# A change to a kernel

A Trainium2 kernel in raw Bass. Each change is traced through the code before it is run; then its result is given, and at the end why.

## The inputs

From the reference program:

~~~python
D_MODEL = 1024
BATCH = 1
SEQ = 1024
DEPTH = 1
CTX_LEN = 256
GRID_W = 64
GLA_HEADS = 4
GLA_DK = 128
GLA_DV = 256
GLA_KW = GLA_HEADS * GLA_DK
GLA_VW = GLA_HEADS * GLA_DV
GATE_RANK = 16
GATE_NORM = 16.0
CHUNK = 64
ROPE_BASE = 10000.0
POOL_WINDOWS = (2, 4, 8, 16)
POOL_GROUPS = 4
POOL_W = D_MODEL
POOL_GW = POOL_W // POOL_GROUPS
EPS = 1e-6
IN_SPLITS = (GLA_KW, GLA_KW, GLA_VW, GLA_VW, GATE_RANK, GATE_RANK, POOL_W, POOL_W, D_MODEL, D_MODEL)
D_IN = 2 * GLA_KW + 2 * GLA_VW + 2 * GATE_RANK + 2 * POOL_W + 2 * D_MODEL
HEAD_DIM = 64
N_HEADS = D_MODEL // HEAD_DIM
N_FOX_HEADS = N_HEADS // 2
N_SB_HEADS = N_HEADS - N_FOX_HEADS
FOX_WIDTH = N_FOX_HEADS * HEAD_DIM
SB_WIDTH = N_SB_HEADS * HEAD_DIM
MIX_WIDTH = FOX_WIDTH + SB_WIDTH
IN_COLS = 3 * FOX_WIDTH + N_FOX_HEADS + 3 * SB_WIDTH
D_FF = ((8 * D_MODEL // 3 + 127) // 128) * 128
CONV_WIDTH = 3
BLOCK_Q = 128
_drawn_inputs = setup_inputs
def setup_inputs(seed=0):
    out = dict(first_inputs(seed))
    for name, value in second_inputs(seed + 1).items():
        if name != "x":
            out[name + "_2"] = value
    return out
def setup_inputs(seed=0):
    import zlib
    import numpy as np
    out = dict(_drawn_inputs(seed))
    spreads = {}
    factors = {'b_mod': 3.776, 'conv_b_2': 5.013}
    for name, (base, spread) in spreads.items():
        noise = np.random.default_rng([zlib.crc32(name.encode()), seed]).standard_normal(out[name].shape)
        drawn = base * np.exp(spread * noise) if base else spread * noise
        out[name] = __import__('jax').numpy.asarray(drawn.astype(out[name].dtype))
    for name, factor in factors.items():
        out[name] = (out[name] * factor).astype(out[name].dtype)
    return out
~~~

## The kernel

This version passes the check below. Parts that the changes do not touch are left out, as marked.

~~~python
import numpy as np
import concourse.bass as bass
from concourse import mybir
F32 = mybir.dt.float32
F32R = mybir.dt.float32r
BF16 = mybir.dt.bfloat16
U8 = mybir.dt.uint8
U16 = mybir.dt.uint16
ALU = mybir.AluOpType
ACT = mybir.ActivationFunctionType
AX = mybir.AxisListType
P = 128
D = 1024
KT = D // P
T = 1024
TT = T // P
TC = 256
NB = 512
EPS = 1e-6
HEADS, DK, DV = 4, 128, 256
# ... lines 21 to 24 left out
POOL_WINDOWS = (2, 4, 8, 16)
LEVELS = (64, 32, 16, 8, 4, 2, 1)
# ... lines 27 to 37 left out
DFF = 2816
FT = DFF // P
R0 = dict(c=0, cc=8, ng=16, bm=24, bgf=48, bgb=52, gg=56, ps=58, ag=66, fg=74, sg=78, fn=82, fin=90, f1=98)
# ... lines 41 to 64 left out
J_ATT = J_FL + 1
# ... lines 66 to 68 left out
FFN_GROUPS = ((0, 8), (8, 8), (16, 6))
class Steps:
# ... lines 71 to 76 left out
    def mark(self, engine, name, ins, turn=None):
        ins.then_inc(self.sems[engine], 1)
        self.n[engine] += 1
        key = (engine, name) if turn is None else (engine, name, turn)
        assert key not in self.at, key
        self.at[key] = (self.n[engine], self.loop.get(engine))
        return ins
    def value(self, engine, name, turn=None):
# ... lines 85 to 88 left out
        if (engine, name) not in table:
# ... lines 90 to 94 left out
        before, per = self.known.get(loop, (0, 1))
        return before + (n - before) + turn * per
    def wait(self, eng, engine, name, turn=None):
        if type(turn) is int and turn < 0:
            return
        eng.wait_ge(self.sems[engine], self.value(engine, name, turn))
    def wait_last(self, eng, engine, names, turn=None):
        self.wait(eng, engine, max(names, key=lambda name: self.value(engine, name, 0)), turn)
    def settle(self, engine, eng):
        eng.sem_inc(self.settled[engine], 1)
        self.n[engine, "settled"] += 1
    def enter(self, engine, name):
        self.loop[engine] = ("loop", engine, name)
        self.before = self.n[engine]
        self.before_settled = self.n[engine, "settled"]
    def leave(self, engine, turns):
        per = self.n[engine] - self.before
        self.at[self.loop[engine]] = (self.before, per)
        self.n[engine] += (turns - 1) * per
        self.n[engine, "settled"] += (turns - 1) * (self.n[engine, "settled"] - self.before_settled)
        self.loop[engine] = None
def program(nc, a, out, known):
    base = (nc.sbuf_base + 511) // 512 * 512
    KB = 1024
    END = 229344 - base
    def sb(name, off, shape, dt=F32):
        return nc.alloc_sbuf_tensor_at(name, shape, dt, offset=base + off)[tuple(slice(None) for _ in shape)]
    H = [sb("H_hi", 0, [P, KT, T], F32R), sb("H_lo", 32 * KB, [P, KT, T], F32R)]
    w_raw = sb("w_raw", 64 * KB, [P, 2, KT, P])
    w_hi = sb("w_hi", 72 * KB, [P, 2, KT, P], F32R)
    w_lo = sb("w_lo", 80 * KB, [P, 2, KT, P], F32R)
    w_third = [sb("w_third_hi", 64 * KB, [P, KT, P], F32R), sb("w_third_lo", 68 * KB, [P, KT, P], F32R)]
    C0 = 88 * KB
    par = sb("par", C0, [P, R0_ROWS + R1_ROWS + R2_ROWS])
    ident = sb("ident", C0 + 1152, [P, P])
    ones = sb("ones", C0 + 1664, [P, P])
# ... lines 131 to 136 left out
    epsc = sb("epsc", C0 + 4128, [P, 1])
    gains = sb("gains", C0 + 4160, [P, KT])
    W0 = C0 + 4608
    def col(name, i=0):
        return par[:, R0[name] + i:R0[name] + i + 1]
    def conv_col(which, i):
        o = R0_ROWS + which * (2 * FT) + i
        return par[:, bass.ds(o, 1)]
    G = [nc.alloc_psum_tensor(f"G{s}", [P, 2 * NB], F32)[:, :] for s in range(2)]
    S2 = nc.alloc_psum_tensor("S2", [P, 2 * NB], F32)[:, :]
    U2 = nc.alloc_psum_tensor("U2", [P, 2 * NB], F32)[:, :]
    U = [U2[:, 0:NB], U2[:, NB:2 * NB]]
# ... lines 149 to 154 left out
    sem = nc.alloc_semaphore
    w_landed = [sem("w_landed0"), sem("w_landed1")]
    w_hi_made, w_ready, gemm_done = sem("w_hi_made"), sem("w_ready"), sem("gemm_done")
    S = Steps(known)
    S.start(nc, ("pe", "act", "dve", "pool"))
    engines = {"pe": nc.tensor, "act": nc.scalar, "dve": nc.vector, "pool": nc.gpsimd}
    def passes(slot, mov, tiles, dst, n_cols=T, late=None):
        return products((w_hi[:, slot], w_lo[:, slot]), mov, tiles, dst, n_cols, late)
    def products(weights, mov, tiles, dst, n_cols, late=None):
        (whi, wlo), (hi, lo) = weights, mov
        halves = [(n, min(NB, n_cols - n * NB)) for n in range((n_cols + NB - 1) // NB)]
# ... lines 166 to 174 left out
    def gemm(j, slot, mov, freed=None, n_cols=T, kt=KT, pair=None, late=None):
        pe = nc.tensor
        pe.wait_ge(w_ready, j + 1)
        if freed:
            S.wait(pe, *freed)
        passes(slot, mov, range(kt), G[slot] if pair is None else pair, n_cols, late).then_inc(gemm_done, 1)
    def load_w(j, slot, src, kt=KT, first=False):
# ... lines 182 to 184 left out
    def split_hi(eng, j, slot, landed, kt=KT, first=False):
# ... lines 186 to 192 left out
    def split_lo(j, slot, kt=KT):
# ... lines 194 to 196 left out
    def split(j, slot, landed, kt=KT):
# ... lines 198 to 201 left out
    def settle(eng, turn=None):
        S.settle({nc.scalar: "act", nc.vector: "dve"}[eng], eng)
# ... lines 204 to 237 left out
    rstd = take("x_rstd", [P, TT])
# ... lines 239 to 274 left out
    SLOTS = len(pre_w)
    ALL_PRE = PRE_JOBS + [("lr", 0)]
# ... lines 277 to 288 left out
    def pre_load(j):
        src, kt = pre_src(*ALL_PRE[j])
# ... lines 291 to 294 left out
    def pre_hi(eng, j):
        kt = pre_src(*ALL_PRE[j])[1]
        hi, raw = pre_w[j % SLOTS][0][:, 0:kt, :], pre_raw[j % SLOTS][:, 0:kt, :]
# ... lines 298 to 302 left out
    def pre_lo(j):
        kt = pre_src(*ALL_PRE[j])[1]
        (hi, lo), raw = (t[:, 0:kt, :] for t in pre_w[j % SLOTS]), pre_raw[j % SLOTS][:, 0:kt, :]
# ... lines 306 to 311 left out
    def pre_gemm(j):
# ... lines 313 to 318 left out
        mov = hc if kind == "ctx" else d_mov if kind == "p" else H
# ... lines 320 to 330 left out
    with nc.Block() as block:
# ... lines 332 to 487 left out
        def _(act):
# ... lines 489 to 491 left out
            def square(k):
# ... lines 493 to 620 left out
        def _(v):
            def do(name, ins):
                S.mark("dve", name, ins)
                S.wait(v, "dve", name)
            def modulation(q):
                S.wait(v, "pe", ("modulation turned", q))
                ms = slice(4 * q, 4 * q + 4)
                bias = par[:, R0["bm"] + 4 * q:R0["bm"] + 4 * q + 4]
# ... lines 629 to 709 left out
            def states(d):
                if d == 0:
                    S.wait(v, "act", "ctx totals")
                for h in range(HEADS):
                    S.wait(v, "pe", ("ctx updates", d, h))
                    far, near = (0, 1) if d == 0 else (1, 0)
# ... lines 716 to 720 left out
            def pool_windows(t):
                g, m, half = t // 2, t % 2, POOL_WINDOWS[t // 2] // 2
# ... lines 723 to 783 left out
        PAIRS = len(LEVELS) + 2
# ... lines 785 to 794 left out
        def row(d, k):
# ... lines 796 to 835 left out
        def _(pe):
# ... lines 837 to 845 left out
            def job(h, i):
                freed = {0: ("act", "gate evac 2", h - 1), 1: ("act", "gate evac 3", h - 1) if h else ("act", "lr"), 2: ("act", "raw k", h),
# ... lines 848 to 1224 left out
        A = [take("A_hi", [P, KT, T], F32R), take("A_lo", [P, KT, T], F32R)]
        X2 = take("x2", [P, KT, T])
        gs, bs = take("tiles_in", [P, 2, T]), take("tiles_made", [P, 2, T])
        a_landed, x2_stored = sem("a_landed"), sem("x2_stored")
        gs_landed = [sem("gs_landed0"), sem("gs_landed1")]
        def tile2(t, k):
            return t[:, bass.ds(k, 1), :].rearrange("p k t -> p (k t)")
        BRANCHES = (("brb", J_BRB, a["w_branch_b"], H), ("bra", J_BRA, a["w_branch_a"], A), ("out", J_OUT, a["w_out"], H))
        def load_pair(j0, w, i, kt=KT):
            for m in range(2):
                load_w(j0 + 2 * i + m, (j0 + m) % 2, slab(w, 2 * i + m), kt)
        def loads_of_8(j0, w, kt=KT, first=0):
            with nc.sync.Fori(first, KT // 2) as i:
                load_pair(j0, w, i, kt)
        def split_pair(j0, i, kt=KT):
            for m in range(2):
                split(j0 + 2 * i + m, (j0 + m) % 2, i + ((j0 + m) // 2 + 1), kt)
        def splits_of(j0, pairs=KT // 2, kt=KT, first=0):
            with nc.gpsimd.Fori(first, pairs) as i:
                split_pair(j0, i, kt)
        def low_parts(j0, first, pairs, kt=KT):
            with nc.gpsimd.Fori(first, pairs) as i:
                for m in range(2):
                    split_lo(j0 + 2 * i + m, (j0 + m) % 2, kt)
        def products_of_8(name, j0, mov, kt=KT, late=None, freed=None):
            for m in range(2):
                gemm(j0 + m, (j0 + m) % 2, mov, freed[m] if freed else None, kt=kt, late=late)
            S.enter("pe", name)
            with nc.tensor.Fori(1, KT // 2) as i:
                for m in range(2):
                    gemm(j0 + 2 * i + m, (j0 + m) % 2, mov, ("dve", f"{name} job {m}", i - 1), kt=kt)
            S.leave("pe", KT // 2)
# ... lines 1257 to 1297 left out
        def _(sp):
            load_pair(J_BRB, a["w_branch_b"], 0)
            sp.wait_ge(gemm_done, J_BRB)
            for k in range(KT):
                sp.dma_start(H[1][:, k, :].bitcast(F32), b_d[k]).then_inc(b_landed[k], 16)
# ... lines 1303 to 1323 left out
        def _(act):
            S.enter("act", "brb")
            with act.Fori(0, KT // 2) as i:
                for m in range(2):
                    k = 2 * i + m
                    S.wait(act, "dve", f"brb job {m}", i - 1)
                    act.dma_start(gs[:, m, :], row(sgb_d, k)).then_inc(gs_landed[m], 16)
                    act.dma_start(tile2(A[1], k).bitcast(F32), row(a_d, k)).then_inc(a_landed, 16)
# ... lines 1332 to 1337 left out
            with act.Fori(0, KT // 2) as i:
                for m in range(2):
                    S.wait(act, "dve", f"mix {m}", i - 1)
                    act.dma_start(gs[:, m, :], row(sga_d, 2 * i + m)).then_inc(gs_landed[m], 16)
# ... lines 1342 to 1346 left out
            for k in range(KT):
                S.wait(act, "dve", "out job", k - 2)
                act.dma_start(gs[:, k % 2, :], a["xT"][k]).then_inc(gs_landed[k % 2], 16)
                S.wait(act, "dve", "out job", k)
                act.dma_start(x2_d[k], X2[:, k, :]).then_inc(x2_stored, 16)
# ... lines 1352 to 1355 left out
        def _(v):
            def do(name, ins):
                S.mark("dve", name, ins)
                return name
# ... lines 1360 to 1362 left out
            with v.Fori(0, KT // 2) as i:
                for m in range(2):
                    k = 2 * i + m
                    S.wait(v, "act", f"a hi {m}", i)
                    do(f"a lo {m}", v.tensor_tensor(tile2(A[1], k), tile2(A[1], k).bitcast(F32), tile2(A[0], k).bitcast(F32), ALU.subtract))
                    v.wait_ge(gemm_done, J_BRB + k + 1)
# ... lines 1369 to 1373 left out
            with v.Fori(0, KT // 2) as i:
                for m in range(2):
                    k = 2 * i + m
                    v.wait_ge(gemm_done, J_BRA + k + 1)
# ... lines 1378 to 1382 left out
                    S.wait(v, "act", f"mix hi {m}", i)
# ... lines 1384 to 1387 left out
            for k in range(KT):
                v.wait_ge(gemm_done, J_OUT + k + 1)
                v.wait_ge(gs_landed[k % 2], 16 * (k // 2) + 16 * (KT + 1))
                S.mark("dve", "out job", v.scalar_tensor_tensor(X2[:, k, :], G[(J_OUT + k) % 2], mod[:, 16 + k, 0:1], gs[:, k % 2, :], ALU.mult, ALU.add), k)
                end = k == KT - 1
                S.wait(v, "act", "out square", k)
                S.mark("dve", "out sum", v.tensor_tensor(bs[:, 0, :] if end else S2, S2, bs[:, 0, :], ALU.add), k)
                S.wait(v, "act", "out scaled square", k)
                S.mark("dve", "out scaled sum", v.tensor_tensor(bs[:, 1, :] if end else U2, U2, bs[:, 1, :], ALU.add), k)
                S.wait(v, "act", "out hi", k)
# ... lines 1398 to 1400 left out
        ROUNDS = 2 * HEADS
# ... lines 1402 to 1425 left out
        ssp = take("square_sums", [P, ROUNDS, TT])
        ss = take("heads_rstd", [P, 2, TT])
        w_in2 = a["w_in_2"]
        o_stored, o_landed = [sem(f"heads_out_stored{k}") for k in range(KT)], [sem(f"heads_out_landed{k}") for k in range(KT)]
        nf_stored, nf_landed, out_stored = sem("forget_sums_stored"), [sem("forget_sums_landed0"), sem("forget_sums_landed1")], [sem("out_stored0"), sem("out_stored1")]
        x2_landed = sem("x2_landed")
# ... lines 1432 to 1468 left out
        for half in range(2):
# ... lines 1470 to 1487 left out
        def _(sp):
# ... lines 1489 to 1492 left out
            sp.wait_ge(gemm_done, J_OUT2)
            for k in EARLY_TILES:
                sp.wait_ge(o_stored[k], 16)
                sp.dma_start(A[1][:, k, :].bitcast(F32), o_d[k]).then_inc(o_landed[k], 16)
            S.wait(sp, "pe", "values", ROUND_GROUPS * (ROUNDS - 1) - 1)
            for k in range(KT):
                sp.dma_start(X2[:, k, :], x2_d[k]).then_inc(x2_landed, 16)
            loads_of_8(J_OUT2, a["w_out_2"], first=1)
        @block.gpsimd
        def _(g):
            for j in (J_FL, J_ATT, J_ATT + 1):
                split(j, j % 2, j // 2 + 1)
            for j in range(J_ATT + 2, J_OUT2 + 2):
                S.wait(g, "act", "w high", j)
                g.tensor_tensor(w_lo[:, j % 2], w_raw[:, j % 2], w_hi[:, j % 2].bitcast(F32), ALU.subtract).then_inc(w_ready, 1)
# ... lines 1508 to 1510 left out
        def _(pe):
            FL_FIRST = 5
            pe.wait_ge(w_ready, J_FL + 1)
            S.wait(pe, "dve", "out job", KT - 2)
            S.wait(pe, "dve", "out lo", FL_FIRST - 1)
            def forget_logits(tiles):
                for t in tiles:
                    if t == KT - 1:
                        S.wait(pe, "dve", "out lo", KT - 1)
# ... lines 1520 to 1531 left out
            S.wait(pe, "dve", "out lo", KT - 2)
            forget_logits(range(FL_FIRST, KT)).then_inc(gemm_done, 1)
# ... lines 1534 to 1536 left out
            def piece(q, p):
                h, part = divmod(p, 3)
                j, half = J_ATT + 3 * q + h // 2, h % 2
                bank = FIRST_BANKS[h] if q == 0 else J
                if part == 0:
                    if half == 0:
                        pe.wait_ge(w_ready, j + 1)
# ... lines 1544 to 1553 left out
                elif part == 2:
                    mm.then_inc(gemm_done, 1)
            def scores(g):
# ... lines 1557 to 1561 left out
                elif tile_of(g - 2)[0] == "f":
                    S.wait(pe, "dve", "first", g - 2)
# ... lines 1564 to 1574 left out
            def turned(g):
                S.wait(pe, "act" if tile_of(g)[0] == "f" else "dve", "made", g)
                for c, b0, n in GROUP_AT[g]:
                    S.wait(pe, *U_FREE[U_AT["p", c] - 2])
                    bank = bank_of_u(("p", c))
                    for b in range(n):
                        mm = pe.transpose(bank[:, b * P:(b + 1) * P], pr[g % 2][:, (b0 + b) * P:(b0 + b + 1) * P], ident)
                    S.mark("pe", "turned", mm, c)
# ... lines 1583 to 1597 left out
            def v_turned(r):
                for half in range(2):
                    S.wait(pe, "dve", "evac", 6 * r + 4 + half)
# ... lines 1601 to 1636 left out
            def early(k):
                pe.wait_ge(w_ready, J_OUT2 + k + 1)
                if k == 0:
                    for t in EARLY_TILES:
                        S.wait(pe, "dve", "heads lo", t)
                    S.wait(pe, "dve", "first", STEPS - 1)
# ... lines 1643 to 1647 left out
            def late(k, tiles, first, last):
# ... lines 1649 to 1657 left out
            S.wait(pe, "dve", "sb diagonals")
            S.mark("pe", "sb spread", over_features(halves_of(S2), bs[:, 0, :]))
            S.wait(pe, "dve", "heads lo", LATE)
            late(0, [LATE], False, True).then_inc(gemm_done, 1)
# ... lines 1662 to 1664 left out
            for k in range(1, KT):
                early(k)
                S.wait(pe, "dve", "out2 late", k - 1)
                late(k, range(HEADS), True, True).then_inc(gemm_done, 1)
        @block.scalar
        def _(act):
            S.wait(act, "pe", "out summed")
# ... lines 1672 to 1689 left out
            def w_high(j):
                act.wait_ge(w_landed[j % 2], 16 * (j // 2 + 1 - J_GLA // 2))
                act.wait_ge(gemm_done, j - 1)
# ... lines 1693 to 1706 left out
            def v_copied(r):
                v = SETS[r % 2][3]
                S.wait(act, "pe", "values", ROUND_GROUPS * (r - 1) - 1)
                for half in range(2):
                    S.wait(act, "pe", "v turned", 2 * r + half)
                    S.mark("act", "v copied", act.activation(v[:, 4 * half:4 * half + 4, :], blocks_of(bank_of_u(("v", 2 * r + half)), 4), ACT.Copy), 2 * r + half)
            def probs_copied(g):
                for c, _, n in GROUP_AT[g]:
                    S.wait(act, "pe", "turned", c)
                    S.wait(act, "pe", "values", c - 2)
                    S.mark("act", "p copied", act.activation(pT[c % 2][:, 0:n, :], blocks_of(bank_of_u(("p", c)), n), ACT.Copy), c)
            def not_taken(g):
                w = (g % TT + 1) * P
                S.wait(act, "pe", "z", g)
                S.wait(act, "dve", "first", g - 2)
                S.mark("act", "not", act.activation(nots[g % 2][:, 0:w], Z[g % 2][:, 0:w], ACT.Sigmoid, scale=-1.0), g)
            def taken(g):
                w = (g % TT + 1) * P
                S.wait(act, "pe", "turned", last_group(g - 2))
                S.mark("act", "taken", act.activation(pr[g % 2][:, 0:w], Z[g % 2][:, 0:w], ACT.Sigmoid), g)
            def probs(g):
                p = pr[g % 2][:, 0:(g % TT + 1) * P]
                S.wait(act, "dve", "first", g)
                n = g % TILES
                S.mark("act", "made", act.activation(p, p, ACT.Exp, scale=-1.0, bias=mn[:, g % 2, :], accum_out=rs[:, n:n + 1]), g)
            def squares(r, part):
                S.wait(act, "dve", "out", 4 * r + 3)
                for t in range(4 * part, 4 * part + 4):
                    if (r, t) != (0, 0):
                        S.wait(act, "act", "square", TT * r + t - 1)
                    S.mark("act", "square", act.activation(dump, ON[:, t, :], ACT.Square, accum_out=ssp[:, r, t:t + 1]), TT * r + t)
            def outT(r):
# ... lines 1739 to 1741 left out
                for half in range(2):
                    S.wait(act, "pe", "out turned", 2 * r + half)
# ... lines 1744 to 1746 left out
            for s in range(-TILES - SHIFT, STEPS + 1):
# ... lines 1748 to 1772 left out
                if 0 <= s < STEPS:
                    if X[r % 2] == "s" and m == 4:
                        if r == 0:
                            act.wait_ge(nf_stored, 16)
                        S.wait(act, "dve", "first", s - m - TT - 1)
                        act.dma_start(fsum[0], nf_d[r:r + 1, :].to_broadcast([P, T])).then_inc(nf_landed[0], 16)
                    if X[r % 2] == "f" and m == 1:
                        S.wait(act, "dve", "first", s - m - 1)
                        act.dma_start(fsum[1], nf_d[r:r + 1, :].to_broadcast([P, T])).then_inc(nf_landed[1], 16)
                    if r and m in (2, 3):
                        if m == 2:
                            outT(r - 1)
                            for half in range(2):
                                S.wait(act, "act", "outT", 2 * r - 2 + half)
# ... lines 1787 to 1797 left out
            S.wait(act, "dve", "heads squares")
            S.mark("act", "heads root", act.activation(ss, ss, ACT.Sqrt, scale=2.0 / D, bias=epsc))
            S.wait(act, "pe", "sb spread")
# ... lines 1801 to 1803 left out
            for k in range(KT):
                S.wait(act, "dve", "out2 job", k)
                S.wait(act, "dve", "out2 sum", k - 1)
# ... lines 1807 to 1809 left out
        def _(v):
            def do(name, ins, turn=None):
                S.mark("dve", name, ins, turn)
                return name
# ... lines 1814 to 1832 left out
            v.wait_ge(gemm_done, J_FL + 1)
# ... lines 1834 to 1841 left out
            def evac(q, h):
                m, half = divmod(h, 2)
                if m == 0:
                    S.wait(v, "pe", "v turned", 2 * q - 1)
# ... lines 1846 to 1851 left out
                if half == 0:
                    S.wait(v, "pe", "half", 6 * q + h)
                else:
                    v.wait_ge(gemm_done, J_ATT + 3 * q + m + 1)
# ... lines 1856 to 1872 left out
            def chain(g):
# ... lines 1874 to 1876 left out
                if x == "f":
# ... lines 1878 to 1880 left out
                    S.wait(v, "pe", "turned", last_group(g - 2))
                    S.wait(v, "pe", "z", g)
                    do("first", v.tensor_tensor_reduce(out=p, in0=fsum[hh][:, 0:w], in1=Z[g % 2][:, 0:w], scale=1.0, scalar=1e30,
                                                       op0=ALU.add, op1=ALU.min, accum_out=mn[:, g % 2, :]), g)
# ... lines 1885 to 1889 left out
                    do("first", v.tensor_tensor_scan(left[:, T - w:T][:, ::-1], n_[:, 0:w][:, ::-1], n_[:, 0:w], 1.0, ALU.mult, ALU.bypass), g)
# ... lines 1891 to 1893 left out
            def out_of(g4):
# ... lines 1895 to 1897 left out
                if g4 % 4 == 0 and r:
                    S.wait(v, "pe", "out turned", 2 * r - 1)
                    S.wait(v, "act", "square", TT * r - 1)
# ... lines 1901 to 1907 left out
            def heads_low(k, src):
                S.wait(v, "act", "heads hi", k)
                do("heads lo", v.tensor_tensor(A[1][:, k, :], src, A[0][:, k, :].bitcast(F32), ALU.subtract), k)
            def normed(k):
# ... lines 1912 to 1941 left out
            S.wait(v, "act", "square", TT * ROUNDS - 1)
            do("heads squares", v.tensor_reduce(ss, ssp.rearrange("p (i x) t -> p x t i", x=2), AX.X, ALU.add))
            heads_low(LATE, OT)
            S.wait(v, "act", "heads root")
# ... lines 1946 to 1948 left out
                diagonals(name, bs[:, x, :], ss[:, x, :])
            S.wait(v, "act", "sb spread")
            do("out2 zero", v.memset(S2, 0.0))
            me("out2 zero")
            S.wait(v, "pe", "fox spread")
            for k in range(KT):
                if k >= 2:
                    normed(k)
                S.wait(v, "pe", "out2 early", k)
                if k:
                    me("out2 job", k - 1)
                do("out2 early", v.tensor_tensor(bs[:, 0, :], E[k % 2], gs[:, 1, :], ALU.mult), k)
                me("out2 early", k)
                me("x2 normed", k)
                do("out2 with sb", v.tensor_tensor(X2[:, k, :], X2[:, k, :], bs[:, 0, :], ALU.add), k)
                me("out2 with sb", k)
                if k == 0:
                    S.wait(v, "act", "fox spread")
                v.wait_ge(gemm_done, J_OUT2 + k + 1)
                do("out2 late", v.tensor_tensor(bs[:, 0, :], G[0], gs[:, 0, :], ALU.mult), k)
                me("out2 late", k)
                do("out2 job", v.tensor_tensor(X2[:, k, :], X2[:, k, :], bs[:, 0, :], ALU.add), k)
                S.wait(v, "act", "out2 square", k)
                do("out2 sum", v.tensor_tensor(S2, S2, bs[:, 1, :], ALU.add), k)
                me("out2 sum", k)
                S.wait(v, "act", "out2 hi", k)
                do("out2 lo", v.scalar_tensor_tensor(H[1][:, k, :], X2[:, k, :], par[:, R0["fn"] + k:R0["fn"] + k + 1], H[0][:, k, :].bitcast(F32), ALU.mult, ALU.subtract), k)
            do("out2 squares", v.tensor_copy(bs[:, 0, :], S2))
# ... lines 1977 to 1982 stand in the diff
                yield g, f0, nf, j, j + 2 * nf
# ... lines 1984 to 2010 stand in the diff
                for m in range(2):
                    if g == 0:
                        if m == 0:
                            S.wait(pe, "dve", "out2 lo", KT - 2)
                        gemm(up + m, (up + m) % 2, H, ("dve", "out2 late", KT - 1), late=("dve", "out2 lo", KT - 1))
                        if m == 0:
                            S.wait(pe, "dve", "out2 squares")
                            S.mark("pe", "out2 summed", over_features(halves_of(S2), bs[:, 0, :]))
                    else:
# ... lines 2020 to 2055 stand in the diff
                    with act.Fori(0, KT // 2) as i:
# ... lines 2057 to 2068 stand in the diff
                            S.mark("act", f"up{g} silu", act.activation(gs[:, 0, :], gs[:, 0, :], ACT.Silu))
# ... lines 2070 to 2146 stand in the diff
                act.wait_ge(S.settled[engine], S.n[engine, "settled"])
    return S.at
def slabs(w, cols, r0=0, kt=KT):
    return np.stack([w[r0:r0 + kt * P, c:c + P].reshape(kt, P, P).transpose(1, 0, 2) for c in cols])
def layout(inputs):
    one = {n: np.asarray(v) for n, v in inputs.items()}
    one |= {n: v[0] for n, v in one.items() if n not in ("c_ctx", "final_norm_g", "final_norm_g_2")}
    rows = [one[n].reshape(-1, P) for n in ("c", "c_ctx", "norm_g", "b_mod", "b_gate_f", "b_gate_b", "gla_norm_g", "pool_scale",
                                            "attn_norm_g_2", "fox_out_g_2", "sb_out_g_2", "ffn_norm_g_2", "final_norm_g_2", "final_norm_g",
                                            "conv_b_2")] + [one["conv_w_2"].reshape(-1, P)]
    eight = range(0, D, P)
    return {
        "xT": one["x"].T.reshape(KT, P, T),
        "ctxT": one["ctx"].T.reshape(KT, P, TC).transpose(1, 0, 2),
        "par": np.concatenate(rows).T,
        "w_mod": one["w_mod"].reshape(KT, P, 6, NB).transpose(2, 1, 0, 3),
        "w_in": slabs(one["w_in"], IN_COLS),
        "w_pool": np.concatenate([slabs(one["w_pool"][g], (0, P), kt=2) for g in range(4)]),
        "w_gate_up_f": one["w_gate_up_f"],
        "w_gate_up_b": one["w_gate_up_b"],
        "w_branch_a": slabs(one["w_branch_a"], eight),
        "w_branch_b": slabs(one["w_branch_b"], eight),
        "w_out": slabs(one["w_out"], eight),
        "w_in_2": slabs(one["w_in_2"], ATT_COLS),
# ... lines 2171 to 2177 stand in the diff
    j = i[:, None]
    levels = np.stack([((j // (2 * s)) == (i // (2 * s))) & ((j % (2 * s) < s) != (i % (2 * s) < s)) for s in LEVELS], 1)
    nf = DK // 4
    freqs = np.power(np.float32(10000.0), -np.arange(nf, dtype=np.float32) / nf).astype(np.float32)
    pos = np.where(i[:, None] < DK // 2, (t // GRID_W)[None], (t % GRID_W)[None]).astype(np.float32)
    angle = (pos * freqs[i % nf][:, None]).astype(np.float32).astype(np.float64)
    sign = np.where(i % (2 * nf) < nf, -1.0, 1.0)[:, None]
    half = np.array([1, 2, 4, 8])[:, None]
    count = np.clip(t + half, 0, T) - np.clip(t - half, 0, T)
    inv = np.broadcast_to((1.0 / count)[:, None, :], (4, P, T))
    mask = np.where(i[None, :] > j, np.float32(1e30), 0.0)
    strict = np.where(i[None, :] >= j, np.float32(-1e30), 0.0)
    words = np.ascontiguousarray(np.stack([np.eye(P), mask, strict], 1).astype(np.float32)).view(np.uint32)
    bits = ((words + 0x7FFF + ((words >> 16) & 1)) >> 16).astype(np.uint16)
    return {
        "identity": np.eye(P, dtype=np.float32),
        "bf16_bits": bits,
        "levels": levels.astype(np.uint8),
        "cos": np.cos(angle).astype(np.float32),
        "sin": (np.sin(angle) * sign).astype(np.float32),
        "inv_count": np.ascontiguousarray(inv).astype(np.float32),
    }
def kernel(**inputs):
    import concourse.bacc as bacc
    from concourse.bass_utils import run_bass_kernel_spmd as run
    arrays = {n: np.ascontiguousarray(value) for n, value in [*layout(inputs).items(), *constants().items()]}
    def write_down(known):
        nc = bacc.Bacc("TRN2", target_bir_lowering=False, num_devices=1)
# ... lines 2206 to 2211 left out
~~~

## The check

Each version is built for the chip and then run in the instruction-level simulator with its race detector on. The run must end, and the outputs must be finite and agree with the reference within bounds. A version can fail by a data race, a semaphore race, a deadlock, NaN or inf, wrong values, a read of memory that it has not written, or a refusal by the build. The simulator fills memory that was never written with NaN and refuses most reads of bytes that still belong to an earlier tile.

## Change 1, to the kernel above

~~~diff
--- before.py
+++ after.py
@@ -1977,6 +1977,23 @@
         w_up, w_down = a["w_up_2"], [a[f"w_down_2_{g}"] for g in range(len(FFN_GROUPS))]
         FFN_DOWN_PARITY = J_FFN % 2
         rN = gains
+        LAST = len(FFN_GROUPS) - 1
+        LAST_F = FFN_GROUPS[LAST][1] - 1
+        ROWS = range(LAST_F + 1)
+        AHEAD = 3
+        row_raw = [sb("down_raw_a", W0 + 56 * KB, [P, 2, D]), sb("down_raw_h", 32 * KB, [P, 4, D])]
+        product = sb("last_product", W0 + (32 + 4 * LAST_F) * KB, [P, T])
+        fin_row = sb("final_row", 16 * KB, [P, D])
+        yr = [sb("y_rows0", 20 * KB, [P, D]), sb("y_rows1", 24 * KB, [P, D])]
+        xr = [sb("x_rows0", 56 * KB, [P, D]), sb("x_rows1", 60 * KB, [P, D])]
+        orow = [sb("out_rows0", 48 * KB, [P, D]), sb("out_rows1", 52 * KB, [P, D])]
+        rows_landed, fin_landed = [sem(f"down_rows_landed{f}") for f in ROWS], sem("final_row_landed")
+        PAIRS = [S2, U2, G[1]]
+        halves = (slice(0, NB), slice(NB, D))
+        def w_row(f):
+            return [t[:, 6 + f, :] for t in A] if f < 2 else [t[:, f - 2, :] for t in H]
+        def raw_row(f):
+            return row_raw[0][:, f, :] if f < 2 else row_raw[1][:, f - 2, :]
         def ffn_jobs():
             j = J_FFN
             for g, (f0, nf) in enumerate(FFN_GROUPS):
@@ -1984,27 +2001,51 @@
                 j += 2 * nf + KT
         @block.sync
         def _(sp):
-            for g, f0, nf, up, down in ffn_jobs():
-                with sp.Fori(0, nf) as f:
+            def load_up(first, end):
+                with sp.Fori(first, end) as f:
                     for m in range(2):
                         load_w(up + 2 * f + m, (up + m) % 2, slab(w_up, 2 * f + (2 * f0 + m)))
-                loads_of_8(down, w_down[g], nf)
+            def load_row(f):
+                sp.dma_start(raw_row(f), w_down[LAST][f]).then_inc(rows_landed[f], 16)
+            for g, f0, nf, up, down in ffn_jobs():
+                if g < LAST:
+                    load_up(0, nf)
+                    loads_of_8(down, w_down[g], nf)
+                else:
+                    load_up(0, 1)
+                    sp.wait_ge(gemm_done, up)
+                    load_row(0)
+                    load_row(1)
+                    load_up(1, nf)
+                    S.wait(sp, "pe", "up last half")
+                    for f in ROWS[2:]:
+                        load_row(f)
+                    sp.wait_ge(gemm_done, down)
+                    sp.dma_start(fin_row, a["final_row"]).then_inc(fin_landed, 16)
             for t in range(TT):
                 for h in range(2):
                     S.wait(sp, ("act", "dve")[h], f"staged {t}")
-                sp.dma_start(out[0, t * P:(t + 1) * P, :], (gs, bs)[t % 2][:, 1, :]).then_inc(out_stored[t % 2], 16)
-            for s in range(2):
-                sp.wait_ge(out_stored[s], 16 * TT // 2)
+                    sp.dma_start(out[0, t * P:(t + 1) * P, halves[h]], orow[t % 2][:, halves[h]]).then_inc(out_stored[t % 2], 16)
+            for n in range(2):
+                sp.wait_ge(out_stored[n], 16 * TT)
         @block.gpsimd
         def _(g_):
+            def row_low(f):
+                S.wait(g_, "act", f"row hi {f}")
+                S.mark("pool", f"row lo {f}", g_.tensor_tensor(w_row(f)[1], raw_row(f), w_row(f)[0].bitcast(F32), ALU.subtract))
             for g, f0, nf, up, down in ffn_jobs():
                 if g == 0:
                     split_pair(up, 0)
-                low_parts(up, 0 if g else 1, nf)
-                last = g == len(FFN_GROUPS) - 1
-                low_parts(down, 0, 1 if last else KT // 2, nf)
-                if last:
-                    splits_of(down, kt=nf, first=1)
+                if g < LAST:
+                    low_parts(up, 0 if g else 1, nf)
+                    low_parts(down, 0, KT // 2, nf)
+                else:
+                    low_parts(up, 0, 1)
+                    row_low(0)
+                    row_low(1)
+                    low_parts(up, 1, nf)
+                    for f in ROWS[2:]:
+                        row_low(f)
         @block.tensor
         def _(pe):
             for g, f0, nf, up, down in ffn_jobs():
@@ -2020,36 +2061,77 @@
                         pair = (up + m) % 2
                         gemm(up + m, pair, H, ("dve", f"down{g - 1} job {(pair - FFN_DOWN_PARITY) % 2}", KT // 2 - 1))
                 S.enter("pe", f"up{g}")
-                with pe.Fori(1, nf) as f:
+                with pe.Fori(1, nf if g < LAST else nf - 1) as f:
                     for m in range(2):
                         gemm(up + 2 * f + m, (up + m) % 2, H, ("dve", f"up{g} normed {m}", f - 1))
-                S.leave("pe", nf)
-                S.wait(pe, "dve", f"up{g} lo", nf - 2)
-                products_of_8(f"down{g}", down, A, nf, late=("dve", f"up{g} lo", nf - 1),
-                              freed=[("dve", f"up{g} normed {m}", nf - 1) for m in range(2)])
-            for t in range(TT):
-                for h in range(2):
-                    if t:
-                        S.wait(pe, ("act", "dve")[h], f"staged {t - 1}")
-                    for b in range(4):
-                        k = 4 * h + b
-                        if (t, k) == (0, 0):
-                            S.wait(pe, "dve", "down2 scaled 0", KT // 2 - 1)
-                        if (t, k) == (0, KT - 1):
-                            S.wait(pe, "dve", "down2 scaled 1", KT // 2 - 1)
-                        mm = pe.transpose(U[h][:, b * P:(b + 1) * P], X2[:, k, t * P:(t + 1) * P], ident)
-                    S.mark("pe", f"out turned {t} {h}", mm)
-                if t == 0:
-                    S.wait(pe, "dve", "down2 squares")
-                    for c in range(TT):
-                        mm = pe.matmul(G[0][:, c:c + 1], bs[:, 0, c * P:(c + 1) * P], ones[:, 0:1], start=True, stop=True)
-                    S.mark("pe", "down2 summed", mm)
+                S.leave("pe", nf if g < LAST else nf - 1)
+                if g < LAST:
+                    S.wait(pe, "dve", f"up{g} lo", nf - 2)
+                    products_of_8(f"down{g}", down, A, nf, late=("dve", f"up{g} lo", nf - 1),
+                                  freed=[("dve", f"up{g} normed {m}", nf - 1) for m in range(2)])
+            gemm(down - 2, up % 2, H, ("dve", f"up{LAST} normed 0", LAST_F - 1))
+            pe.wait_ge(w_ready, down)
+            S.wait(pe, "dve", f"up{LAST} normed 1", LAST_F - 1)
+            slot = (up + 1) % 2
+            parts = (w_hi[:, slot], w_lo[:, slot])
+            for k in range(KT):
+                for w, mov, first, end in ((parts[0], H[0], k == 0, False), (parts[0], H[1], False, False), (parts[1], H[0], False, k == KT - 1)):
+                    for n in range(2):
+                        mm = pe.matmul(G[slot][:, halves[n]], w[:, k, :], mov[:, k, halves[n]], start=first, stop=end)
+                if k == 3:
+                    S.mark("pe", "up last half", mm)
+            mm.then_inc(gemm_done, 1)
+            def rows(t, fs, ns=(0, 1)):
+                for f in fs:
+                    for x, w in ((0, 0), (0, 1), (1, 0)):
+                        for n in ns:
+                            mm = pe.matmul(PAIRS[t % 3][:, halves[n]], A[x][:, f, t * P:(t + 1) * P], w_row(f)[w][:, halves[n]],
+                                           start=f == 0 and x + w == 0, stop=f == LAST_F and x == 1)
+                            if f == LAST_F and x == 1:
+                                S.mark("pe", f"rows {t} {n}", mm)
+            def turned(t):
+                S.wait(pe, *(("act", f"x rows {t - 1}") if t else ("dve", "up last normed 1")))
+                for k in range(KT):
+                    mm = pe.transpose(G[0][:, k * P:(k + 1) * P], X2[:, k, t * P:(t + 1) * P], ident)
+                S.mark("pe", f"turned {t}", mm)
+            S.wait(pe, "dve", f"up{LAST} lo", LAST_F - 1)
+            S.wait(pe, "dve", "up last normed 0")
+            for f in ROWS[:-1]:
+                S.wait(pe, "pool", f"row lo {f}")
+                for t in range(AHEAD):
+                    rows(t, [f])
+            turned(0)
+            S.wait(pe, "pool", f"row lo {LAST_F}")
+            S.wait(pe, "dve", "up last lo")
+            for t in range(AHEAD):
+                rows(t, [LAST_F])
+            for t in range(1, AHEAD):
+                turned(t)
+                rows(AHEAD, ROWS[2 * t - 2:2 * t])
+            turned(AHEAD)
+            rows(AHEAD, ROWS[4:])
+            for t in range(AHEAD + 1, TT):
+                S.wait(pe, "dve", f"y {t - 3} 1")
+                if t < TT - 1:
+                    rows(t, ROWS[:3])
+                    turned(t)
+                    rows(t, ROWS[3:])
+                else:
+                    rows(t, ROWS[:3], [0])
+                    turned(t)
+                    rows(t, ROWS[3:], [0])
+                    rows(t, ROWS, [1])
         @block.scalar
         def _(act):
             S.wait(act, "pe", "out2 summed")
             S.mark("act", "out2 root", act.activation(bs[:, 1, :], S2, ACT.Sqrt, scale=1.0 / D, bias=epsc))
             def next_high(j0, i, m):
                 split_hi(act, j0 + 2 * i + (m + 2), (j0 + m) % 2, i + ((j0 + m) // 2 + 2))
+            def row_high(f):
+                act.wait_ge(rows_landed[f], 16)
+                S.mark("act", f"row hi {f}", act.activation(w_row(f)[0], raw_row(f), ACT.Copy))
+            def tap(name, m, k):
+                S.mark("act", f"{name} tap {m}", act.activation(gs[:, m, :], bs[:, 0, :], ACT.Identity, bias=conv_col(0, k), scale=conv_col(3, k)))
             act.wait_ge(w_ready, J_FFN + 2)
             for g, f0, nf, up, down in ffn_jobs():
                 if g:
@@ -2057,12 +2139,15 @@
                         for m in range(2):
                             next_high(up - KT, i, m)
                     S.wait(act, "dve", f"down{g - 1} job 1", KT // 2 - 1)
+                if g == LAST:
+                    row_high(0)
+                    row_high(1)
                 S.enter("act", f"up{g}")
-                with act.Fori(0, nf) as f:
+                with act.Fori(0, nf if g < LAST else nf - 1) as f:
                     for m in range(2):
                         S.wait(act, "dve", f"up{g} normed {m}", f)
                         settle(act, f)
-                        S.mark("act", f"up{g} tap {m}", act.activation(gs[:, m, :], bs[:, 0, :], ACT.Identity, bias=conv_col(0, f + (f0 + m * FT)), scale=conv_col(3, f + (f0 + m * FT))))
+                        tap(f"up{g}", m, f + (f0 + m * FT))
                         next_high(up, f, m)
                         if m == 0:
                             S.wait(act, "dve", f"up{g} conv 0", f)
@@ -2070,77 +2155,115 @@
                     S.wait(act, "dve", f"up{g} act", f)
                     settle(act, f)
                     S.mark("act", f"up{g} hi", act.activation(tile2(A[0], f), tile2(A[1], f).bitcast(F32), ACT.Copy))
-                S.leave("act", nf)
-                if g == len(FFN_GROUPS) - 1:
-                    S.enter("act", "down2")
-                    with act.Fori(0, KT // 2) as i:
-                        for m in range(2):
-                            S.wait(act, "dve", f"down2 job {m}", i)
-                            settle(act, i)
-                            S.mark("act", f"down2 square {m}", act.activation(bs[:, m, :], tile2(X2, 2 * i + m), ACT.Square))
-                    S.leave("act", KT // 2)
-            S.wait(act, "pe", "down2 summed")
-            S.mark("act", "down2 root", act.activation(rN, G[0][:, 0:TT], ACT.Sqrt, scale=1.0 / D, bias=epsc))
-            S.wait(act, "dve", "down2 rstd")
+                S.leave("act", nf if g < LAST else nf - 1)
+            S.wait(act, "dve", "up last normed 0")
+            tap("up last", 0, FT - 1)
+            S.wait(act, "dve", "up last conv 0")
+            S.mark("act", "up last silu", act.activation(gs[:, 0, :], gs[:, 0, :], ACT.Silu))
+            row_high(2)
+            row_high(3)
+            S.wait(act, "dve", "up last normed 1")
+            tap("up last", 1, 2 * FT - 1)
+            row_high(4)
+            row_high(5)
+            S.wait(act, "dve", "up last act")
+            S.mark("act", "up last hi", act.activation(A[0][:, LAST_F, :], product, ACT.Copy))
+            def x_rows(t):
+                S.wait(act, "pe", f"turned {t}")
+                if t >= 2:
+                    S.wait(act, "dve", f"y {t - 2} 1")
+                S.mark("act", f"x rows {t}", act.activation(xr[t % 2], G[0], ACT.Copy))
+            x_rows(0)
             for t in range(TT):
-                S.wait(act, "pe", f"out turned {t} 0")
-                if t >= 2:
-                    act.wait_ge(out_stored[t % 2], 16 * (t // 2))
-                S.mark("act", f"staged {t}", act.activation((gs, bs)[t % 2][:, 1, 0:NB], U[0], ACT.Identity, scale=rN[:, t:t + 1]))
+                if t + 1 < TT:
+                    x_rows(t + 1)
+                for h in range(2):
+                    S.wait(act, "dve", f"y {t} {h}")
+                    S.mark("act", f"square {t} {h}", act.activation(gs[:, h, 0:NB], yr[t % 2][:, halves[h]], ACT.Square, accum_out=ss[:, h, t:t + 1]))
+                    S.wait(act, "act", f"square {t} {h}")
+                    if h == 0:
+                        S.mark("act", f"first half {t}", act.activation(ssp[:, 0, t:t + 1], ss[:, 0, t:t + 1], ACT.Identity, scale=1.0 / D, bias=epsc))
+                S.wait(act, "act", f"first half {t}")
+                S.mark("act", f"root {t}", act.activation(rN[:, t:t + 1], ss[:, 1, t:t + 1], ACT.Sqrt, scale=1.0 / D, bias=ssp[:, 0, t:t + 1]))
+                S.wait(act, "dve", f"rstd {t}")
+                S.mark("act", f"staged {t}", act.activation(orow[t % 2][:, halves[0]], orow[t % 2][:, halves[0]], ACT.Identity, scale=rN[:, t:t + 1]))
         @block.vector
         def _(v):
             def do(name, ins):
                 S.mark("dve", name, ins)
                 return name
+            def normed_u(name, m, pair):
+                do(f"{name} normed {m}", v.tensor_tensor(bs[:, 0, :], pair, bs[:, 1, :], ALU.mult))
+            def near(name, m, k):
+                y = gs[:, m, :]
+                do(f"{name} near {m}", v.scalar_tensor_tensor(y[:, 1:T], bs[:, 0, 0:T - 1], conv_col(2, k), y[:, 1:T], ALU.mult, ALU.add))
+            def conv(name, m, k):
+                y = gs[:, m, :]
+                do(f"{name} conv {m}", v.scalar_tensor_tensor(y[:, 2:T], bs[:, 0, 0:T - 2], conv_col(1, k), y[:, 2:T], ALU.mult, ALU.add))
             S.wait(v, "act", "out2 root")
             do("out2 rstd", v.reciprocal(bs[:, 1, :], bs[:, 1, :]))
             S.wait(v, "dve", "out2 rstd")
             for g, f0, nf, up, down in ffn_jobs():
                 S.enter("dve", f"up{g}")
-                with v.Fori(0, nf) as f:
+                with v.Fori(0, nf if g < LAST else nf - 1) as f:
                     for m in range(2):
                         k = f + (f0 + m * FT)
-                        y, u = gs[:, m, :], bs[:, 0, :]
                         v.wait_ge(gemm_done, up + 2 * f + m + 1)
                         if m == 0:
                             S.wait(v, "dve", f"up{g} act", f - 1)
                         else:
                             S.wait(v, "dve", f"up{g} conv 0", f)
-                        do(f"up{g} normed {m}", v.tensor_tensor(u, G[(up + m) % 2], bs[:, 1, :], ALU.mult))
+                        normed_u(f"up{g}", m, G[(up + m) % 2])
                         S.wait(v, "act", f"up{g} tap {m}", f)
-                        do(f"up{g} near {m}", v.scalar_tensor_tensor(y[:, 1:T], u[:, 0:T - 1], conv_col(2, k), y[:, 1:T], ALU.mult, ALU.add))
+                        near(f"up{g}", m, k)
                         S.wait(v, "dve", f"up{g} near {m}", f)
-                        do(f"up{g} conv {m}", v.scalar_tensor_tensor(y[:, 2:T], u[:, 0:T - 2], conv_col(1, k), y[:, 2:T], ALU.mult, ALU.add))
+                        conv(f"up{g}", m, k)
                     S.wait(v, "act", f"up{g} silu", f)
                     S.wait(v, "dve", f"up{g} conv 1", f)
                     do(f"up{g} act", v.tensor_tensor(tile2(A[1], f).bitcast(F32), gs[:, 0, :], gs[:, 1, :], ALU.mult))
                     S.wait(v, "act", f"up{g} hi", f)
                     do(f"up{g} lo", v.tensor_tensor(tile2(A[1], f), tile2(A[1], f).bitcast(F32), tile2(A[0], f).bitcast(F32), ALU.subtract))
-                S.leave("dve", nf)
-                last = g == len(FFN_GROUPS) - 1
-                if last:
-                    do("down2 zero", v.memset(S2, 0.0))
-                S.enter("dve", f"down{g}")
-                with v.Fori(0, KT // 2) as i:
-                    for m in range(2):
-                        k = 2 * i + m
-                        v.wait_ge(gemm_done, down + k + 1)
-                        do(f"down{g} job {m}", v.tensor_tensor(tile2(X2, k), tile2(X2, k), G[(down + m) % 2], ALU.add))
-                        if last:
-                            S.wait(v, "act", f"down2 square {m}", i)
-                            do(f"down2 sum {m}", v.tensor_tensor(S2, S2, bs[:, m, :], ALU.add))
-                            do(f"down2 scaled {m}", v.tensor_scalar(tile2(X2, k), tile2(X2, k), par[:, bass.ds(k + R0["fin"], 1)], None, ALU.mult))
-                            S.wait(v, "dve", f"down2 scaled {m}", i)
-                S.leave("dve", KT // 2)
-            do("down2 squares", v.tensor_copy(bs[:, 0, :], S2))
-            S.wait(v, "act", "down2 root")
-            do("down2 rstd", v.reciprocal(rN, rN))
-            S.wait(v, "dve", "down2 rstd")
+                S.leave("dve", nf if g < LAST else nf - 1)
+                if g < LAST:
+                    S.enter("dve", f"down{g}")
+                    with v.Fori(0, KT // 2) as i:
+                        for m in range(2):
+                            k = 2 * i + m
+                            v.wait_ge(gemm_done, down + k + 1)
+                            do(f"down{g} job {m}", v.tensor_tensor(tile2(X2, k), tile2(X2, k), G[(down + m) % 2], ALU.add))
+                    S.leave("dve", KT // 2)
+            for m in range(2):
+                k = (m + 1) * FT - 1
+                v.wait_ge(gemm_done, down - 1 + m)
+                S.wait(v, "dve", *(("up last conv 0",) if m else (f"up{LAST} act", LAST_F - 1)))
+                normed_u("up last", m, G[(up + m) % 2])
+                S.wait(v, "act", f"up last tap {m}")
+                near("up last", m, k)
+                S.wait(v, "dve", f"up last near {m}")
+                conv("up last", m, k)
+            S.wait(v, "act", "up last silu")
+            S.wait(v, "dve", "up last conv 1")
+            do("up last act", v.tensor_tensor(product, gs[:, 0, :], gs[:, 1, :], ALU.mult))
+            S.wait(v, "act", "up last hi")
+            do("up last lo", v.tensor_tensor(A[1][:, LAST_F, :], product, A[0][:, LAST_F, :].bitcast(F32), ALU.subtract))
             for t in range(TT):
-                S.wait(v, "pe", f"out turned {t} 1")
-                if t >= 2:
-                    v.wait_ge(out_stored[t % 2], 16 * (t // 2))
-                do(f"staged {t}", v.tensor_scalar((gs, bs)[t % 2][:, 1, NB:D], U[1], rN[:, t:t + 1], None, ALU.mult))
+                y, o_t = yr[t % 2], orow[t % 2]
+                S.wait(v, "act", f"x rows {t}")
+                for h in range(2):
+                    S.wait(v, "pe", f"rows {t} {h}")
+                    if t >= 2:
+                        S.wait(v, "act", f"square {t - 2} {h}")
+                    do(f"y {t} {h}", v.tensor_tensor(y[:, halves[h]], PAIRS[t % 3][:, halves[h]], xr[t % 2][:, halves[h]], ALU.add))
+                    if t == 0 and h == 0:
+                        v.wait_ge(fin_landed, 16)
+                    if t >= 2 and h == 0:
+                        v.wait_ge(out_stored[t % 2], 32 * (t // 2))
+                    S.wait(v, "dve", f"y {t} {h}")
+                    do(f"scaled {t} {h}", v.tensor_tensor(o_t[:, halves[h]], y[:, halves[h]], fin_row[:, halves[h]], ALU.mult))
+                S.wait(v, "act", f"root {t}")
+                do(f"rstd {t}", v.reciprocal(rN[:, t:t + 1], rN[:, t:t + 1]))
+                S.wait(v, "dve", f"rstd {t}")
+                do(f"staged {t}", v.tensor_scalar(o_t[:, halves[1]], o_t[:, halves[1]], rN[:, t:t + 1], None, ALU.mult))
         @block.scalar
         def _(act):
             for engine in ("act", "dve"):
@@ -2171,7 +2294,9 @@
         "forget_bias_2": one["forget_bias_2"].reshape(S_HEADS, 1),
         "w_out_2": slabs(one["w_out_2"], eight),
         "w_up_2": slabs(one["w_up_2"], [f * P + m * DFF for f in range(FT) for m in range(2)]),
-    } | {f"w_down_2_{g}": slabs(one["w_down_2"], eight, f0 * P, nf) for g, (f0, nf) in enumerate(FFN_GROUPS)}
+        "final_row": np.broadcast_to(one["final_norm_g_2"], (P, D)),
+        f"w_down_2_{len(FFN_GROUPS) - 1}": one["w_down_2"][FFN_GROUPS[-1][0] * P:].reshape(-1, P, D),
+    } | {f"w_down_2_{g}": slabs(one["w_down_2"], eight, f0 * P, nf) for g, (f0, nf) in enumerate(FFN_GROUPS[:-1])}
 def constants():
     t = np.arange(T)
     i = np.arange(P)
~~~

### Trace

**1. The diff by hunk.**
- Setup: `row_raw`, `product`, `fin_row`, `yr`, `xr` and `orow` are placed over H and A. `PAIRS = [S2, U2, G[1]]`. New `rows_landed[6]` and `fin_landed`.
- - sync: group 2 loads its first pair of up jobs, then rows 0 and 1 of `w_down`, then its other up jobs, then rows 2..5, then the final gain row. The output is stored in halves.
- gpsimd: `row_low(f)`; the splits for down2 are gone.
- tensor: the up2 loop is shortened by one trip and the last pair is written out with "up last half". Then come `rows` into PAIRS and `turned` into G[0].
- scalar: `row_high`, last taps, `x_rows`, squares, root, staged half 0.
- vector: last pair written out, then y, scaled, rstd, staged half 1.
- layout: `final_row`; group 2 of `w_down` becomes rows.

**2. Bytes of the overlays.** W0 starts the phase area. The names match A_hi at W0, A_lo at W0+32K and X2 at W0+64K, though `take` itself is left out. LAST = 2, LAST_F = 5.
- `product` is at W0+52K, which is A[1] tile 5.
- `row_raw[0]` is at W0+56K, which is A[1] tiles 6 and 7. `row_raw[1]` is at 32K, which is H[1] tiles 0..3.
- `w_row(f)` low parts are the same bytes as the raw rows. High parts are A[0] tiles 6, 7 and H[0] tiles 0..3.
- `fin_row` is H[0] tile 4 and `yr` is H[0] tiles 5, 6. `orow` is H[1] tiles 4, 5 and `xr` is H[1] tiles 6, 7.
No two live buffers share bytes.

**3. Do rows 0 and 1 land over A while down1 reads it?** `sp.wait_ge(gemm_done, up)` comes first. It counts jobs 0..up-1, so down1 is complete. The high parts follow `rows_landed[f]`, so they inherit that order.

**4. Rows 2..5 over H[1] tiles 0..3.** The last up job runs k outermost and marks "up last half" at k == 3. Matmuls complete in program order (the Trainium skill's TensorE page), so tiles 0..3 of both H parts have been read when sync passes `S.wait(sp, "pe", "up last half")`. `fin_row` waits for `gemm_done` >= down. `yr`, `xr` and `orow` are written after PE marks that follow that job.

**5. Job counts.** With nf = 6, the scalar loop runs f = 0..4, and `next_high` makes jobs up+2..up+11 = down-1. Pool makes low parts for up, up+1, then rows 0, 1, then up+2..down-1. `w_ready` therefore reaches down, which the last job asks for. The PE loop runs f = 1..4. The waits on normed 0 and 1 at turn 4 match the last trip of the vector loop. `S.leave("pe", nf - 1)` has no marks in its loop, so its count adds zero.

**6. Can scalar and pool block each other over rows 0 and 1?** Scalar does `row_high(0)` after job up+1's high part. Pool finishes low parts up and up+1 before `row_low(0)`. Sync's row loads need only down1. No cycle forms.

**7. Which pair does each of the last jobs use?** Vector's normed m reads `G[(up + m) % 2]`. PE waits normed 0 before `rows(2, ...)` writes G[1], and normed 1 before `turned(0)` writes G[0]. That needs up odd. `w_landed[j % 2]` is counted as `j // 2 + 1 - J_GLA // 2`, which is exact only for even J_GLA. Four heads and three runs of 8 then make J_FL even, if the left-out constants hold nothing else. J_ATT is odd, and 24 + 8 further jobs keep J_FFN odd. The constants are not printed, so this rests on derivation.

**8. Last pair on vector and scalar.** k = 21 and 43, matching `f + f0 + m*FT` at f = 5. Normed 1 overwrites `bs[:, 0, :]` after conv 0, and tap 0 was already awaited. Silu waits conv 0. `product` is written after silu and conv 1, then "up last hi", then "up last lo". PE waits "up last lo" before row 5. In order.

**9. `rows`, first trips.** For f = 0..4 and t = 0, 1, 2, the targets are S2, U2, G[1]. `start` falls at f == 0 with x + w == 0, once per bank half, and `stop` at f == 5, x == 1. Earlier readers of S2 are ordered: vector waited "out2 root" long before. Each PSUM half is one 2 KiB bank, so the interleaved groups do not share one.

**10. `rows(3)`: who frees S2?** `PAIRS[3 % 3]` is S2, which holds tile 0's result. Its readers are vector's `y 0 0` and `y 0 1`: `v.tensor_tensor(y[:, halves[h]], PAIRS[t % 3][:, halves[h]], ...)`. PE's sequence after closing tiles 0, 1, 2 is:
- t = 1: `turned(1)`, then `rows(AHEAD, ROWS[0:2])`. Its first matmul has start=True and overwrites S2.
- t = 2: `turned(2)`, `rows(3, ROWS[2:4])`.
- `turned(3)`, `rows(3, ROWS[4:])`.
Is there a wait on `y 0 1` before the first of these? The printed `S.wait(pe, "dve", f"y {t - 3} 1")` is in the loop from AHEAD + 1 = 4, so its first trip waits `y 1 1`.

**11. Does `turned(1)` bring the order indirectly?** It waits "x rows 0". Scalar's `x_rows(0)` waits only "turned 0", since `t >= 2` is false, and comes before any scalar wait on a y mark. "x rows 1", awaited by `turned(2)`, is issued at the top of scalar's t = 0 trip, before `S.wait(act, "dve", "y 0 0")`. Only `x_rows(2)` waits `y 0 1`, and PE meets it at `turned(3)`, after four of the six rows of tile 3 have gone into S2.

**12. Can the in-order queues close it?** Vector and PE are separate engines. Vector's `y 0 0` waits "x rows 0" and "rows 0 0". `y 0 1` stands behind `fin_landed` and `scaled 0 0`, so nothing bounds it against PE. Between "rows 0 1" and the overwrite PE has only the row-5 products of tiles 1 and 2 and eight transposes. That is distance in time, not an order. It is a PE write against a vector read in the same bank and quadrants, which the Trainium skill's PSUM page names as a collision when they meet.

**13. Later tiles.** `rows(4)` into U2 waits `y 1 1`, `rows(5)` into G[1] waits `y 2 1`, and `rows(7)` waits `y 4 1`. G[0] is guarded each time by "x rows t-1". Only tile 3 is uncovered.

**14. The tail.** `first half` is ss0/D + eps and root adds ss1/D, so the sum is right. `orow` reuse waits 32*(t//2), with two stores of 16 per tile. The end waits 16*8 = 128 = 4 * 32. `yr` reuse waits `square t-2 h`, and `xr` reuse waits `y t-2 1`. The places of `ss` and `ssp` are left out. `w_down_2_2` has 768 rows, hence [6, P, D].

**15. Weighing.** No refusal, cycle or wrong formula appears in the printed lines. The missing order between `y 0 0`, `y 0 1` and the first products of tile 3 in S2 is present on every schedule as an absent edge. The race detector should report it even if the values happen to come out right. The parity in step 7 is a smaller doubt of the same kind. The forecast is a data race on PSUM S2.

Verdict before the run: it fails with a data race (chance of passing: 6 in 100).

### Result

The version failed with a data race.

~~~text
PsumBankConflict: PSUM bank conflict (core 0): PE WRITE(S2) and the earlier DVE READ(S2) both use PSUM bank 4, partitions 0-31, and nothing orders them: the earlier instruction is DVE instruction #1243 and engine PE is only synchronized with DVE instructions through #1242.
Prior Instruction I-18303 : DVE TensorTensor wait:S[pe_steps]>=758 out=[dt.float32@y_rows0_15600_set:[[1024, 128], [1, 512]]] in=[dt.float32@S2_set:[[1024, 128], [1, 512]], dt.float32@x_rows0_15602_set:[[1024, 128], [1, 512]]] op=AluOpType.add  update:S[dve_steps]++1
Current Instruction I-17276 :  PE Matmult out=[dt.float32@S2_set:[[1024, 128], [1, 512]]] in=[dt.float32r@A_hi_7089_set+6144:[[8192, 128], [1, 512]], dt.float32r@A_hi_7089_set+384:[[8192, 128], [1, 128]]] start_tensor_calc=True stop_tensor_calc=False tile_size=(128, 128) tile_position=(0, 0) 
~~~

## Trying a fix

Step 10 found this fault: DVE #1243 (I-18303) is `y 0 0`, while I-17276 is tile 3's row 0 product, by offsets 384 = 3 * 128 and 6144 = 6 * 1024. PE is ordered only through #1242. A wait on `y 0 1` before `rows(AHEAD, ...)` covers both halves.

~~~diff
--- before.py
+++ after.py
@@ -2108,4 +2108,5 @@
             for t in range(1, AHEAD):
                 turned(t)
+                S.wait(pe, "dve", "y 0 1")
                 rows(AHEAD, ROWS[2 * t - 2:2 * t])
             turned(AHEAD)
~~~

Vector issues `y 0 0` before `y 0 1`, so the wait orders both reads of S2 before tile 3's first product. `y 0 1` needs `rows 0 1`, `x rows 0` and `fin_landed`, none of which needs a later PE instruction, so no cycle forms. The second trip repeats a satisfied wait. Later tiles already wait for `y {t - 3} 1`. The remaining risk is a fault further along, in the tail or in left-out buffer places. Chance of passing: 90 in 100.

The patched version passed the check.

The run confirms that the wait closes the conflict on S2 and that nothing behind it fails the check; the patched version was not run on a chip. The patch cures the fault. It gives up the overlap of tile 3's first products with vector's reads of tile 0, and since `y 0 1` stands behind `fin_landed` and `scaled 0 0` on vector's queue, those products now come after these too. On the second trip it adds no order. The printed lines show no other place to mend, and the change's design stays whole.

## Why change 1 failed

The Trainium skill's PSUM page gives the rule: two engines on one bank and quadrant need an order. Before the change PE wrote its output tiles into U, and each reuse stood behind `S.wait(pe, ("act", "dve")[h], f"staged {t - 1}")`. On a chip nothing prevents a collision or an early overwrite of tile 0; whether they meet in time is not run.

The trace in hindsight. The forecast was right. Steps 10 and 11 decided it.

Step 6 overstates with "Sync's row loads need only down1". `load_up(0, 1)` stands ahead of them on the same queue, and the waits inside `load_w` are left out. No cycle turned up there, since the patched version keeps those lines and passes.

Step 7 rested on left-out constants and a derived parity, and step 2 on the unprinted `take`. The repair changes none of these lines, so the patched version's pass settles both doubts for the checker. Step 13's finding that only tile 3 is uncovered fits a repair of one wait.

To carry over. When a change rotates PSUM accumulators over tiles and peels the first tiles out of the loop, check for each reuse, the first one above all, that the tensor engine's first matmul there is ordered, by its own wait or through a chain of waits, after the last read of the earlier tile.
